# A change to a kernel

A Trainium2 kernel in Tile. Each change is traced through the code before it is run; then its result is given, and at the end why.

## The inputs

From the reference program:

~~~python
D_MODEL = 1024
BATCH = 1
SEQ = 256
DEPTH = 1
RET_WIDTH = D_MODEL
RET_HEADS = 8
RET_HEAD_DIM = RET_WIDTH // RET_HEADS
RET_CHUNK = 128
ROPE_BASE = 10000.0
LRU_WIDTH = D_MODEL
LRU_BLOCKS = 8
LRU_BLOCK_DIM = LRU_WIDTH // LRU_BLOCKS
LRU_C = 8.0
CONV_WIDTH = 4
MIX_WIDTH = RET_WIDTH + LRU_WIDTH
IN_SPLITS = (RET_WIDTH, 2 * RET_WIDTH, 3 * RET_WIDTH, 4 * RET_WIDTH, 4 * RET_WIDTH + LRU_WIDTH)
IN_WIDTH = 4 * RET_WIDTH + 2 * LRU_WIDTH
NORM_EPS = 1e-6
D_MIX = D_MODEL
HEAD_DIM = 64
ATTN_WIDTH = D_MIX // 2
CONV_WIDTH_2 = D_MIX // 4
POOL_WIDTH = D_MIX - ATTN_WIDTH - CONV_WIDTH_2
N_ATTN_HEADS = ATTN_WIDTH // HEAD_DIM
POOL_WINDOWS = (2, 4, 8, 16)
N_POOL_GROUPS = len(POOL_WINDOWS)
POOL_GROUP = POOL_WIDTH // N_POOL_GROUPS
CONV_K = 3
MOBA_BLOCK = 256
MOBA_TOP_K = 3
NUM_BUCKETS = 32
MAX_DISTANCE = 1024
D_FF = ((8 * D_MODEL // 3 + 255) // 256) * 256
IN_COLS = 3 * ATTN_WIDTH + 3 * CONV_WIDTH_2 + POOL_WIDTH
DEEPNORM_ALPHA = (2.0 * DEPTH) ** 0.25
def setup_inputs(seed=0):
    out = dict(first_inputs(seed))
    for name, value in second_inputs(seed + 1).items():
        if name != "x":
            out[name + "_2"] = value
    for name, value in third_inputs(seed + 2).items():
        if name != "x":
            out[name + "_3"] = value
    return out
def setup_inputs(seed=0):
    import zlib
    import numpy as np
    out = dict(_drawn_inputs(seed))
    spreads = {}
    factors = {'conv_b': 3.721,
     'gate_a_b': 8.0,
     'gate_x_b': 8.0,
     'mem_norm_3': 8.0,
     'ffn1_norm_3': 5.315,
     'xattn_norm_3': 8.0,
     'ffn2_norm_3': 5.523,
     'rwkv_w1_3': 8.0,
     'rwkv_w2_3': 8.0,
     'rwkv_a0_3': 6.872,
     'rwkv_k_k_3': 8.0,
     'rwkv_k_a_3': 5.341,
     'rwkv_ln_w_3': 6.423,
     'rwkv_ln_b_3': 8.0,
     'gmlp_v_norm_3': 33.467,
     'gmlp_b_s_3': 5.336}
    for name, (base, spread) in spreads.items():
        noise = np.random.default_rng([zlib.crc32(name.encode()), seed]).standard_normal(out[name].shape)
        drawn = base * np.exp(spread * noise) if base else spread * noise
        out[name] = __import__('jax').numpy.asarray(drawn.astype(out[name].dtype))
    for name, factor in factors.items():
        out[name] = (out[name] * factor).astype(out[name].dtype)
    return out
~~~

## The kernel

This version passes the check below. Parts that the changes do not touch are left out, as marked.

~~~python
import math
from contextlib import ExitStack
import numpy as np
import concourse.bass as bass
import concourse.tile as tile
from concourse import mybir
from concourse._compat import with_exitstack
F32 = mybir.dt.float32
R32 = mybir.dt.float32r
F16 = mybir.dt.float16
I32 = mybir.dt.int32
AF = mybir.ActivationFunctionType
ALU = mybir.AluOpType
AX = mybir.AxisListType
P = 128
T = 256
# ... lines 17 to 62 left out
def _rope():
    inv = 10000.0 ** (-np.arange(0, P, 2, dtype=np.float64) / P)
    ang = np.arange(T, dtype=np.float64)[None, :] * inv[:, None]
# ... lines 66 to 86 left out
def _pool_counts():
    pos = np.arange(1, T + 1, dtype=np.float32)
    rows = [np.repeat((np.float32(1) / np.minimum(pos, np.float32(w)))[None], 64, 0) for w in (2, 4, 8, 16)]
    a = np.concatenate(rows).reshape(2, P, T).transpose(1, 0, 2)
# ... lines 91 to 113 left out
def blocks_of(i):
    w = {}
    a = i["w_in"]
    for n, key in enumerate(("in_q", "in_k", "in_v", "in_gr", "in_x", "in_gl")):
        part = a[:, n * D:(n + 1) * D]
        w[key] = _groups(part) if key == "in_v" else _tiles(part)
# ... lines 120 to 162 left out
def arrays_of(i):
# ... lines 164 to 166 left out
    out["vecs"] = np.ascontiguousarray(np.concatenate([_vec(i[n]) for n, _ in VECS], 1))
# ... lines 168 to 186 left out
class Block:
# ... lines 188 to 195 left out
    def both(self, s):
        h, o = divmod(s.start, WB // 2)
        return self.parts[h][:, :, o:o + s.stop - s.start]
class Pair:
# ... lines 200 to 206 left out
    def hi(self, k, n=None, i=0):
        k, o = divmod(k, 4)
        return self.parts[k][:, o if n is None else slice(o, o + n), i]
# ... lines 210 to 213 left out
class Net:
# ... lines 215 to 238 left out
    def nm(self, s):
        self.n += 1
        return f"{s}_{self.n}"
# ... lines 242 to 244 left out
    def slot(self, shape, dt=F32):
# ... lines 246 to 258 left out
    def psum(self, tag="d", bufs=4, cols=512):
        return self.pp.tile([P, cols], F32, tag=tag, name=self.nm("ps" + tag), bufs=bufs)
# ... lines 261 to 288 left out
        self.later(1, f, post=True)
    def chain(self, *fs):
        for i, f in enumerate(fs):
            self.later(i + 1, f)
    def later(self, n, f, post=False):
        (self.post if post else self.pre).append([n, f])
# ... lines 295 to 309 left out
    def _dma(self, chunks=1):
        key, j = self.plan[self.dma_i]
        t = self.slot([P, WB])
        n = WB // chunks
        for c in range(chunks):
            self.nc.sync.dma_start(t[:, c * n:(c + 1) * n], self.io["w_" + key][j][:, c * n:(c + 1) * n])
# ... lines 316 to 321 left out
    def _split(self):
# ... lines 323 to 327 left out
        s = slice(part * WB // 2, (part + 1) * WB // 2)
# ... lines 329 to 367 left out
    def take(self, key, hold=False, both=True):
        i = self.take_i
        assert self.plan[i][0] == key, (self.plan[i], key)
        if not hold:
            self.done()
        self._need(i, int(both))
# ... lines 374 to 395 left out
    def mul(self, out, w, x, k, first, last, wide=False):
        mm = self.nc.tensor.matmul
        self.clock += 0.43 if len(w) == 1 else 0.3 if wide else 0.32
        self.idle = 0.0
        if len(w) == 1:
            mm(out[:, :T], w[0], x[:, k], start=first, stop=last)
            return
        if wide:
            mm(out, w[0], x.two(k), start=first, stop=False)
        else:
            mm(out[:, :T], w[0], x.hi(k), start=first, stop=False)
            mm(out[:, :T], w[0], x.lo(k), start=False, stop=False)
        mm(out[:, :T], w[1], x.hi(k), start=False, stop=last)
    def mul_tok(self, out, x, k, t, block, s, first, last):
        mm = self.nc.tensor.matmul
# ... lines 411 to 413 left out
        ts = slice(t * P, (t + 1) * P)
        if block.whole is not None:
            mm(out, x[:, k, ts], block[s][0], start=first, stop=last)
            return
        hi, lo = x.hi(k)[:, ts], x.lo(k)[:, ts]
        if wide:
            w = block[s]
            mm(out, hi, w[0], start=first, stop=False)
            mm(out, hi, w[1], start=False, stop=False)
            mm(out, lo, w[0], start=False, stop=last)
        else:
            mm(out, hi, block.both(s), start=first, stop=False)
            mm(out[:, :T], lo, block[s][0], start=False, stop=last)
    def linear(self, key, x, kt, mt, evict, drain=True, late=None, extra=None, before=None, spare=2, wide=False):
        n0 = {8: 4, 16: 2}.get(kt, 0) if late is None else late
        extra = extra or (1 if kt > 8 else 4)
        if n0:
            blocks = [self.take(key, hold=b > 0) for b in range(n0 * kt // 16)]
            ps = [self.psum("xd"[m >= spare]) for m in range(n0)]
            for k in range(kt):
                if before:
                    before(k)
                for m in range(n0):
                    b, j = divmod(m * kt + k, 16)
                    s = slice(j * P, (j + 1) * P)
# ... lines 439 to 447 left out
        for m in range(n0, mt):
            ps = self.psum()
            for k in range(kt):
                j = m * kt + k
                if j % 16 == 0:
                    block = self.take(key, both=False)
                elif j % 16 == 8:
                    self.second()
                s = slice((j % 16) * P, (j % 16 + 1) * P)
# ... lines 457 to 466 left out
            if m < mt - 1:
                for _ in range(n):
# ... lines 469 to 474 left out
            if m == mt - 1:
                for _ in range(n):
# ... lines 477 to 482 left out
    def linear_tok(self, key, x, ng, evict, drain=True, every=2, late=False, extra=False):
        held = []
        for g in range(ng):
            ps = [self.psum() for _ in range(2)]
            for k in range(KD):
                if k % 4 == 0:
                    block = self.take(key, both=False)
                elif k % 4 == 2:
                    self.second()
                s = slice(k % 4 * 512, (k % 4 + 1) * 512)
# ... lines 493 to 522 left out
    def rms_start(self, gname, g0=0, halves=True, final=False, want="rows"):
# ... lines 524 to 549 left out
    def rms_stats(self, st, at=2, short=False):
        if st["want"] != "rows":
# ... lines 552 to 561 left out
            if at:
                self.later(at, cols)
# ... lines 564 to 567 left out
            at += 2
# ... lines 569 to 584 left out
        if at:
            self.later(at, run)
# ... lines 587 to 591 left out
        ps = self.psum("x")
# ... lines 593 to 596 left out
    def setup(self):
# ... lines 598 to 600 left out
        ps = self.psum("x")
        for _ in range(self.WARM):
# ... lines 603 to 607 left out
        key, j = self.plan[0]
        self.raw[0] = self.slot([P, WB])
        tiles = lambda a: a.rearrange("p (m k c) -> p m k c", m=2, k=KD)
        for a, b in self.STEPS:
            nc.sync.dma_start(xf[:, a * T:b * T], io["x0"][:, a * T:b * T])
            nc.sync.dma_start(tiles(self.raw[0])[:, :, a:b], tiles(io["w_" + key][j])[:, :, a:b])
# ... lines 614 to 622 left out
        for _ in range(2):
# ... lines 624 to 628 left out
    def block1(self):
# ... lines 630 to 660 left out
        self.hl[0].parts = [self.slot([P, 2, WB // 2], R32) for _ in range(2)]
        for a, b in self.STEPS:
            for k in range(a, b):
                self.split(x[:, k], xp.hi(k), xp.lo(k), self.col("norm_in_g", k))
            for m, t in enumerate(self.hl[0].parts):
                s = slice(a * P, b * P)
# ... lines 667 to 697 left out
        held = []
        def ev_x(m, ps):
# ... lines 700 to 702 left out
            for j, ps in held:
                nc.vector.tensor_mul(xr[:, j], ps[:, :T], r)
                at = 2 if m > 4 else 1 + j // 2
                self.later(at, lambda j=j: last(j))
                self.later(at + 1, lambda j=j: taps(j))
                self.later(at + 2, lambda j=j: gate(j))
# ... lines 709 to 746 left out
        for n, at in enumerate((7, 9, 11, 14, 16, 19, 21, 23)):
            self.later(at, lambda n=n: scan(n))
# ... lines 749 to 788 left out
        def attend(h, pt):
# ... lines 790 to 794 left out
            at = lambda t: room[1][:, t, h * P:(h + 1) * P]
            def copy():
                for t in range(2):
                    self.act(at(t), po[:, t * P:(t + 1) * P], accum_out=mu[:, 2 * h + t:2 * h + t + 1])
                self.ts(mu[:, 2 * h:2 * h + 2], mu[:, 2 * h:2 * h + 2], -1.0 / P)
            def squares():
                for t in range(2):
                    i = 2 * h + t
                    self.act(self.tmp("t")[:, :P], at(t), AF.Square, bias=mu[:, i:i + 1], accum_out=gv[:, i:i + 1])
# ... lines 804 to 826 left out
        def gate_out(k, ps, other):
# ... lines 828 to 830 left out
            def silu():
                o[0] = other()
                self.act(g, g, AF.Silu)
            def out():
                nc.vector.tensor_mul(g, o[0], g)
                self.split(g, yp.hi(k), yp.lo(k), lazy=True)
# ... lines 837 to 861 left out
    def ln_finish(self, st, gname, bname, nxt=None, units=(2, 2, 2)):
# ... lines 863 to 867 left out
        ps = self.psum("x")
# ... lines 869 to 881 left out
        ps = self.psum("x")
# ... lines 883 to 909 left out
        self.rms_stats(nxt, at=3)
    def mem_start(self):
# ... lines 912 to 916 left out
        def end():
            self.drop(m)
            r = self.rms_stats(st, at=0)
# ... lines 920 to 925 left out
        self.later(8, end, post=True)
        self.mem_dram = self.pd.tile([2, P, WB], F32, name="mem_dram", tag="mem_dram")
        self.fill_n = 0
    def fill(self, n=1):
        out = []
        x = self.mem["xp"]
        for u in range(self.fill_n, self.fill_n + n):
# ... lines 933 to 939 left out
            if u < 8:
                for k in range(KD):
                    s = slice((u % 2 * 8 + k) * P, (u % 2 * 8 + k + 1) * P)
                    self.mul(ps, self.mem_w[s], x, k, k == 0, k == KD - 1, wide=True)
                out.append(lambda u=u, ps=ps: self.merge(self.mem_k[:, u], ps))
            else:
                g, t = divmod(u - 8, 2)
                for k in range(KD):
                    self.mul_tok(ps, x, k, t, self.mem_w, slice(k * 256, (k + 1) * 256), k == 0, k == KD - 1)
# ... lines 949 to 966 left out
    def mem_load(self):
        self.mem_k, self.mem_v = self.slot([P, KD, T]), self.slot([P, 2, D])
        for i, t in enumerate((self.mem_k, self.mem_v)):
# ... lines 970 to 983 left out
    def block2(self, st):
# ... lines 985 to 1004 left out
        v, at = vat[:, :2], vat[:, 2:]
# ... lines 1006 to 1011 left out
        def soft(h):
            s = slice(64 * (h % 2), 64 * (h % 2) + 64)
# ... lines 1014 to 1017 left out
            parts = ((0, slice(0, P)), (1, slice(P, 384)))
# ... lines 1019 to 1035 left out
        def attend(h, e):
# ... lines 1037 to 1041 left out
            def out():
                for t in range(2):
                    self.act(at[:, t, h * 64:(h + 1) * 64], po[:, t * 64:(t + 1) * 64], scale=S[:, h, t:t + 1])
# ... lines 1045 to 1047 left out
        def turned(m):
            pt = self.psum("x")
            for t in range(2):
                nc.tensor.transpose(pt[:, t * P:(t + 1) * P], at[:, t, m * P:(m + 1) * P], self.ident)
# ... lines 1052 to 1158 left out
    def swiglu(self, st, f, l, nxt):
# ... lines 1160 to 1163 left out
        rows = {}
        def ev(g, t, ps):
            s = rows[g, t] = self.tmp("t")
# ... lines 1167 to 1176 left out
        def turn(g):
# ... lines 1178 to 1182 left out
            for i in range(2):
                for t in range(2):
                    nc.tensor.transpose(pt[:, i * T + t * P:i * T + (t + 1) * P], rows[g, t][:, i * P:(i + 1) * P],
                                        self.ident)
            both = pt.rearrange("p (i t) -> p i t", i=2)
            hi, lo = hp.hi(m, 2), hp.lo(m, 2)
            rest = lambda: nc.vector.tensor_sub(lo, both, hi.bitcast(F32))
            if g < KF // 2 - 1:
                self.soon(lambda: nc.scalar.copy(hi, both))
                self.later(1, rest)
            else:
                nc.scalar.copy(hi, both)
# ... lines 1195 to 1205 left out
    def xattn(self, st, l, nxt):
# ... lines 1207 to 1215 left out
        def soft(h):
# ... lines 1217 to 1227 left out
            def expo():
                for t in range(2):
                    s = slice(t * T, (t + 1) * T)
                    self.act(e[:, s], ps[:, s], AF.Exp, scale=rc16[:, t:t + 1], bias=mx[:, h, t:t + 1],
                             accum_out=S[:, h, t:t + 1])
            def scale():
                nc.vector.reciprocal(S[:, h], S[:, h])
                for t in range(2):
                    s = slice(t * T, (t + 1) * T)
# ... lines 1237 to 1274 left out
    def gmlp(self, st, nxt):
# ... lines 1276 to 1281 left out
        v = [self.slot([P, 2 * D]) for _ in range(2)]
# ... lines 1283 to 1303 left out
        def mix(m, u):
            pv = self.psum("x")
            for c in range(2):
                nc.tensor.matmul(pv[:, c * P:(c + 1) * P], v[c][:, m * P:(m + 1) * P], ws[:, m], start=True, stop=True)
            t = self.tmp("t")
            def out():
                self.stt(t.rearrange("p (c t) -> p c t", c=2), pv[:, :T].rearrange("p (c t) -> p c t", c=2),
                         self.col("gmlp_v_norm_3", m), bs[:, m:m + 1].to_broadcast([P, 2, P]), ALU.mult, ALU.add)
                nc.vector.tensor_mul(t, t, u)
                self.split(t, yp.hi(m), yp.lo(m), lazy=True)
# ... lines 1314 to 1329 left out
    def rwkv(self, st, nxt):
        nc, io, x, r = self.nc, self.io, self.x, st["r"]
        mm, mul, add = nc.tensor.matmul, ALU.mult, ALU.add
# ... lines 1333 to 1344 left out
        wl = [self.slot([P, WB]) for _ in range(3)]
        for t, n in zip(wl, ("lora1", "lora2", "lora3")):
            nc.sync.dma_start(t[:, :io[n].shape[1]], io[n])
        h, dx = self.slot([P, KD, T]), self.slot([P, KD, T])
        parts = lambda key: self.slot([P, KD, T]) if key in self.WHOLE else Pair(self, KD)
# ... lines 1350 to 1373 left out
        def inputs(k):
# ... lines 1375 to 1382 left out
            ts[k] = [self.tmp("t") for _ in range(3)]
            for u, i in zip(ts[k], (1, 4, 5)):
# ... lines 1385 to 1398 left out
        def room():
            BK.extend(self.slot([P, 4, 2, 4, 64]) for _ in range(2))
# ... lines 1401 to 1410 left out
        def lora(k):
            if k == 0:
                psl.extend(self.psum("x") for _ in range(2))
            for n, (t, w, c) in enumerate(zip(ts.pop(k), (c1[:, k, :64], c1[:, k, 64:], g1[:, k]), (0, 64, P))):
                for s in range(2):
                    mm(psl[s][:, c:c + w.shape[1]], t[:, s * P:(s + 1) * P], w, start=k == n == 0, stop=k == 7,
                       skip_group_check=True)
# ... lines 1418 to 1430 left out
        def turn():
            pt = [self.psum("x") for _ in range(2)]
            for n, (c, w) in enumerate(((0, P), (P, P), (T, 32))):
# ... lines 1434 to 1441 left out
        def total(i, m, t, sl):
            if i == m == 0:
                sums.append(self.psum("x"))
            for s in range(2):
                c = i * 32 + s * 16 + 2 * m
                mm(sums[0][:, c:c + 2], t[:, s * P:(s + 1) * P], sl, start=True, stop=True)
        sqs = []
        def ev_k(m, ps):
            if m % 2 == 0:
                sqs.append(self.tmp("e", 512, bufs=4))
            sq = sqs[-1][:, m % 2 * T:m % 2 * T + T]
            nc.scalar.copy(outer(BK, m), q4(ps[:, :T]))
            self.act(inner(BK, m), q4(ps[:, :T]), scale=self.col("rwkv_k_k_3", m))
            self.act(sq, ps[:, :T], AF.Square, scale=self.col("rwkv_k_k_3", m))
            self.later(1, lambda: total(0, m, sq, sel))
        def norms(f):
            nv, n_, na = (nn[:, i, :, 8 * f:8 * f + 8] for i in range(3))
            self.ts(nv, sums[0][:, :32].rearrange("p (s h) -> p s h", s=2)[:, :, 8 * f:8 * f + 8], 1e-24, None, ALU.max)
            self.rsqrt(n_, nv, na)
            self.later(1, lambda: turn_norms(f))
        def turn_norms(f):
            ps = self.psum("x")
            for s in range(2):
                nc.tensor.transpose(ps[:8, s * P:(s + 1) * P], nn[:, 1, s, 8 * f:8 * f + 8], self.ident)
            self.soon(lambda: nc.scalar.copy(nt[:8, f], ps[:8, :T]))
        self.later(5, lambda: norms(0), post=True)
        self.later(9, lambda: norms(1), post=True)
        def lora2(m):
            ps, pa = self.psum("x"), self.psum("x")
            s = slice(1024 + m * P, 1024 + (m + 1) * P)
            mm(ps[:, :T], wl[0][:64, s], tw[:64, 0], start=True, stop=True)
            mm(pa[:, :T], wl[0][64:, s], tw[64:, 0], start=True, stop=True)
            ring = late[0]
            L, ta, ka = self.tmp("t"), ring[:, m % 3], ring[:, 3 + m % 5]
            kr, beta = outer(BK, m), inner(BK, m)
            ip = pe = None
            p4 = lambda i: pe[:, :, i:i + 64].rearrange("p (c e) s -> p c e s", e=2)
            def acts():
                self.act(L, ps[:, :T], AF.Tanh, scale=0.5, bias=w0h[:, m:m + 1])
                self.act(ta, pa[:, :T], AF.Tanh, scale=0.5, bias=a0h[:, m:m + 1])
                self.act(ka, ta, scale=kah[:, m:m + 1], bias=kb[:, m:m + 1])
                self.act(L, L, bias=self.one)
            def scan():
                nc.vector.tensor_tensor_scan(L, reset, L, 0.0, op0=mul, op1=add)
                nc.vector.tensor_mul(q4(ka), kr, q4(ka))
            def exps():
                nonlocal ip, pe
                ip, pe = self.tmp("t"), self.tmp("e", 512, bufs=4)[:, :260].rearrange("p (c s) -> p c s", c=4)
                nb = self.psum("x")
                mm(nb[:, :T], heads[:, m % 4], nt[:, m // 4], start=True, stop=True)
                self.soon(lambda: nc.vector.tensor_mul(beta, beta, q4(nb[:, :T])))
                nc.gpsimd.memset(pe[:, :, 0:1], 1.0)
                self.act(ip, L, AF.Exp, scale=NDEC / 2)
                self.act(pe[:, :, 1:], L.rearrange("p (c s) -> p c s", c=4), AF.Exp, scale=-NDEC / 2)
            def inverses():
                nc.vector.tensor_mul(kr, q4(ka), q4(ip))
                self.stt(ip, ta, 1.0, ip, add, mul)
            def scaled():
                nc.vector.tensor_mul(inner(AR, m), beta, p4(0))
                self.stt(beta, q4(ip), 0.5, beta, mul, mul)
                nc.gpsimd.tensor_copy(pend[:, m], pe[:, :, 64])
            def with_r():
                rho = outer(AR, m)
                nc.vector.tensor_mul(q4(ka), rho, q4(ka))
                nc.vector.tensor_mul(rho, rho, p4(1))
                self.later(1, lambda: total(1, m, ka, selr[:, m]))
                if m < 6:
                    self.later(1, lambda: self.mid.append(lambda: gram(m)))
                else:
                    self.later(1, lambda: gram(m))
            self.soon(acts)
            self.chain(scan, exps, inverses, scaled)
            late_r[m] = with_r
        def gates(m):
            ps = self.psum("x")
            for i in range(2):
                s, o = slice((m + i) * P, (m + i + 1) * P), ps[:, i * T:(i + 1) * T]
                mm(o, wl[1][:, s], tw[:, 1], start=True, stop=False)
                mm(o, wl[1][:, 1024 + (m + i) * P:1024 + (m + i + 1) * P], tw[:, 2], start=False, stop=True)
            nc.scalar.copy(flat(g[:, m:m + 2]), ps)
        G, BT = [], []
        Gh = lambda hd: G[hd // 4][:, hd % 4]
        def gram(m):
            if m % 2 == 0:
# ... lines 1526 to 1536 stand in the diff
            if m % 2:
                send(m // 2)
            if m == 7:
                fetch()
        def by_tokens(m):
            if m % 4 == 0:
                BT.append(self.slot([P, 4, 4, P]))
            bk = BK[m // 4][:, m % 4].rearrange("p c (e q) s -> p (c e) (q s)", e=2)
            t = self.tmp("e", 512, bufs=4)
            nc.vector.tensor_mul(t.rearrange("p (c s) -> p c s", c=4), bk, pend[:, m, :, None].to_broadcast([P, 4, P]))
            def turn():
                pt = self.psum("x")
                for c in range(4):
                    nc.tensor.transpose(pt[:, c * P:(c + 1) * P], t[:, c * P:(c + 1) * P], self.ident)
                nc.scalar.copy(flat(BT[m // 4][:, m % 4]), pt)
                if m % 4 == 3:
                    self.drop(BK[m // 4])
            self.later(1, turn)
        blk = [slice(32 * i, 32 * i + 32) for i in range(4)]
        copies = [nc.scalar.copy, nc.vector.tensor_copy]
        dram = [self.pd.tile([P, 32, 32], F32, name=n, tag=n) for n in ("low_dram", "inv_dram")]
        sq = lambda a: a.rearrange("p (s t) -> p s t", s=32)
        def send(i):
            gq = G[i].rearrange("p h (c e) t -> p h c e t", e=2)
            for n, s in enumerate(blk):
                o = 32 * n + 8 * i
                nc.sync.dma_start(dram[0][o:o + 8].rearrange("q s t -> s q t"), gq[s, :, :, 1 - n // 2, s])
        def fetch():
            uy.append(self.slot([P, WB]))
            nc.sync.dma_start(sq(uy[0][:, :1024]), dram[0])
            y = uy[0][:, 1024:]
            nc.gpsimd.memset(y, 0.0)
            nc.gpsimd.memset(y[:, ::33], 1.0)
        def column(s):
            u, y = sq(uy[0][:, :1024]), sq(uy[0][:, 1024:])
            j, t = s + 1, 31 - s
            w = self.tmp("t")[:, :j * t].rearrange("p (j t) -> p j t", j=j)
            nc.vector.tensor_mul(w, u[:, s:j, j:].to_broadcast([P, j, t]), y[:, :j, s:j].to_broadcast([P, j, t]))
            nc.vector.tensor_sub(y[:, :j, j:], y[:, :j, j:], w)
        def gather():
            inv.append(self.slot([P, 32, 64]))
            nc.gpsimd.memset(flat(inv[0]), 0.0)
            nc.sync.dma_start(dram[1], sq(uy[0][:, 1024:]))
            for n in (0, 2, 1, 3):
                s = blk[n]
                nc.sync.dma_start(inv[0][s, :, blk[n % 2]], dram[1][s].rearrange("q j t -> j q t"))
        uy, inv = [], []
        def beside(i):
            X = sq(uy[0][:, :1024])
            ps = {}
            at = lambda p: slice(p * 32, (p + 1) * 32)
            def across():
                ps[0] = self.psum("x")
                for p in range(8):
                    hd, cp = divmod(8 * i + p, 2)
                    for n, c in ((0, 2 * cp + 1), (2, 2 * cp)):
                        mm(ps[0][blk[n + 1], at(p)], Gh(hd)[blk[n], c, blk[n + 1]], X[blk[n], 8 * i + p],
                           start=True, stop=True)
                for n in (0, 2):
                    copies[n // 2](flat(X[blk[n + 1], 8 * i:8 * i + 8]), ps[0][blk[n + 1], :T])
            def corner():
                ps[0] = self.psum("x")
                for p in range(8):
                    for n in (0, 2):
                        mm(ps[0][blk[n], at(p)], X[blk[n + 1], 8 * i + p], inv[0][blk[n + 1], 8 * i + p, blk[1]],
                           start=True, stop=True)
                for n in (0, 2):
                    self.ts(inv[0][blk[n], 8 * i:8 * i + 8, blk[1]], ps[0][blk[n], :T].rearrange("p (a c) -> p a c", c=32), -1.0)
            return across, corner
        def zipped(steps, n):
            def run():
                for f in steps[:n]:
                    f()
                del steps[:n]
                if steps:
                    self.later(1, run)
            self.later(1, run)
        AR, late, late_r = [], [], {}
        def room_r():
            xr.append(parts("rw_r"))
            late.append(self.slot([P, KD, T]))
            self.keep = 1
        self.later(5, room_r)
        for k in range(KD):
            self.later(5 + k // 3, lambda k=k: mixed(0, k, xr[0]))
        for m in range(8):
            self.later(m + 5, lambda m=m: lora2(m))
        self.linear("rw_k", xk, KD, 8, ev_k, drain=False, late=4, before=before)
        self.done()
        self.drop(xk)
        AR.extend(self.slot([P, 4, 2, 4, 64]) for _ in range(2))
        xv = dx if "rw_v" in self.WHOLE else parts("rw_v")
        for k in range(KD):
            self.later(1 + k // 2, lambda k=k: mixed(3, k, xv))
        def mixes_end():
            self.drop(h, *[] if xv is dx else [dx])
            self.keep = 3
        self.later(4, mixes_end)
        self.later(5, lambda: self.drop(wl[0]))
        self.keep, self.raws = 1, 1
        def ev_r(m, ps):
            nc.scalar.copy(outer(AR, m), q4(ps[:, :T]))
            self.soon(late_r[m])
        self.linear("rw_r", xr[0], KD, 8, ev_r, drain=False, late=0)
# ... lines 1641 to 1649 stand in the diff
        def ev_v(gr, t, ps):
            for e in range(2):
                s = slice(64 * e, 64 * e + 64)
                nc.scalar.copy(SV[t][s, e, gr * 512:(gr + 1) * 512], ps[s])
        self.keep, self.raws, self.limit = 0, 2, self.take_i + 4
        self.linear_tok("rw_v", xv, 2, ev_v, drain=False, every=1)
        self.done()
        self.drop(xv)
        nc.vector.tensor_copy(nn[:, 3], sums[0][:, 32:64].rearrange("p (s h) -> p s h", s=2))
        bonus = nn[:, 3]
        self.drain()
        self.drop(cst)
        work = self.slot([P, WB])
        Rs = work[:, :1024].rearrange("p (f m i) -> p f m i", f=2, m=8)
        ST = work[:, 1024:1536].rearrange("p (m i) -> p m i", m=8)
        SD = work[:, 1536:].rearrange("p (m i) -> p m i", m=8)
        yt = self.slot([P, 2, D])
        bst = self.tmp("bst2", [P, 16, 6], bufs=1)
        bag = self.tmp("bag2", [P, 32, 2], bufs=1)
        gn = self.tmp("gn", [P, 3, 32], bufs=1)
        m4 = lambda a: a.rearrange("p (m i) -> p m i", m=4)
        rows = [(slice(64 * e, 64 * e + 64), slice(64 - 64 * e, P - 64 * e)) for e in (0, 1, 0, 1)]
        svf = lambda c: SV[c // 2][:, c % 2].rearrange("p (m f i) -> p m f i", m=8, f=2)
# ... lines 1673 to 1730 stand in the diff
            s = slice(16 * t, 16 * t + 16)
            def stats(i):
                for hd in range(4 * i, 4 * i + 4):
                    nc.vector.bn_stats(bst[:, hd], y[:, hd])
                for hd in range(4 * i, 4 * i + 4):
                    nc.vector.bn_aggr(bag[:, t * 16 + hd], bst[:, hd])
            def factor():
                self.ts(gn[:, 0, s], bag[:, s, 1], 64e-5, None, add)
                self.rsqrt(gn[:, 1, s], gn[:, 0, s], gn[:, 2, s])
            def apply(q):
                hs, s = slice(8 * q, 8 * q + 8), slice(t * 16 + 8 * q, t * 16 + 8 * q + 8)
                nc.vector.tensor_sub(y[:, hs], y[:, hs], bag[:, s, 0:1].to_broadcast([P, 8, 64]))
                nc.vector.tensor_mul(y[:, hs], y[:, hs], gn[:, 1, s, None].to_broadcast([P, 8, 64]))
            return [lambda i=i: stats(i) for i in range(4)] + [factor] + [lambda q=q: apply(q) for q in range(2)]
        def bonuses(q, t):
            for e in range(2):
                p, hs = slice(64 * e, 64 * e + 64), slice(8 * q, 8 * q + 8)
                sv = SV[t][p, e].rearrange("p (h i) -> p h i", h=16)[:, hs]
                nc.vector.tensor_mul(bv[p, t].rearrange("p (h i) -> p h i", h=16)[:, hs], sv,
                                     bonus[p, t, hs, None].to_broadcast([64, 8, 64]))
        def gated(m, t):
            pt, o = self.psum("x"), slice(t * P, (t + 1) * P)
            for n, src in enumerate((yt, bv)):
                nc.tensor.transpose(pt[:, n * P:(n + 1) * P], src[:, t, m * P:(m + 1) * P], self.ident)
            def out():
                self.act(yo[:, m, o], pt[:, :P], scale=self.col("rwkv_ln_w_3", m), bias=self.col("rwkv_ln_b_3", m))
                nc.vector.tensor_add(yo[:, m, o], yo[:, m, o], pt[:, P:T])
                nc.vector.tensor_mul(yo[:, m, o], yo[:, m, o], g[:, m, o])
# ... lines 1759 to 1765 stand in the diff
        self.drop(*wl[1:])
        for i in range(0, 32, 8):
            for n in (0, 2):
                nc.vector.transpose(uy[0][blk[n], 32 * i:32 * i + 256], inv[0][blk[n], i:i + 8, blk[0]])
        steps = [beside(i) for i in range(4)]
        for n in range(2):
            for st in steps:
                st[n]()
        self.drop(*uy)
        bv, yo = self.slot([P, 2, D]), self.slot([P, KD, T])
        self.limit = None
        for q in range(2):
            for t in range(2):
                self.later(2 + 4 * q + 2 * t, lambda q=q, t=t: bonuses(q, t))
        for i, f in enumerate(normal(0)):
            self.later(15 + i, f)
        for m in range(8):
# ... lines 1783 to 1789 stand in the diff
                        self.tock()
                        self.pump()
        blocks = []
        steps = normal(1)
        def half(m, t):
            ps, o = self.psum(), slice(t * P, (t + 1) * P)
            for k in range(KD):
                j = m % 2 * KD + k
                mm(ps[:, :P], blocks[m // 2][j * P:(j + 1) * P][0], yo[:, k, o], start=k == 0, stop=k == KD - 1)
            def evict():
                nc.vector.tensor_add(x[:, m, o], ps[:, :P], x[:, m, o])
                if t:
                    self.rms_feed(nx, m, x[:, m])
            self.later(1 + 2 * (1 - t), evict)
        nx = None
        for m in range(8):
            self.tick()
            if m % 2 == 0:
                blocks.append(self.take("rw_o", hold=True))
            half(m, 0)
            self.pump()
            for f in steps[m:m + 1 + (m == 5)] if m < 6 else []:
                f()
            if m in (5, 6):
                for i in range(4):
                    gated(4 * (m - 5) + i, 1)
                    self.tock()
            if m == 6:
                self.drop(work, *inv, *SV, *G, *BT, *AR)
                nx = nxt()
        for m in range(8):
            self.tick()
            half(m, 1)
            self.tock()
            if m % 2:
                self.drop(*self.cur.pop(0).parts)
            self.pump()
        self.drain()
        self.drop(yt, bv, g, yo)
        self.mem_load()
        self.rms_stats(nx)
        return nx
    def final(self, st):
        self.drain()
        for k, n in ((0, 1), (1, 1), (2, 2), (4, 2), (6, 2)):
            xg = st["xg"][:, k:k + n]
            self.nc.vector.tensor_mul(xg, xg, st["r"][:, None].to_broadcast([P, n, T]))
            self.nc.sync.dma_start(self.io["out"][:, k * T:(k + n) * T], xg.rearrange("p k t -> p (k t)"))
    def store(self):
        self.nc.sync.dma_start(self.io["out"], self.x.rearrange("p k t -> p (k t)"))
def program(tc, io, plan, dev=None):
    with ExitStack() as ctx:
        net = Net(ctx, tc, io, plan)
        ctx.enter_context(tc.manual_schedule())
        net.setup()
        def begin(*a, **kw):
            st = net.rms_start(*a, **kw)
            for k in range(KD):
                net.rms_feed(st, k, net.x[:, k], lazy=False)
            net.rms_stats(st)
            return st
        start = lambda *a, **kw: lambda: net.rms_start(*a, **kw)
        if dev == "b1":
            st = net.block1()
            net.drain()
            for k in range(KD):
                net.stt(net.x[:, k], net.x[:, k], net.col("norm_out_g", k), st["r"], ALU.mult, ALU.mult)
            net.store()
        elif dev == "b12":
            net.block2(net.block1())
            net.store()
        elif dev == "ffn":
            st = net.swiglu(begin("ffn1_norm_3"), "ffn1", 0, start("mix_norm_3", halves=False))
            net.store()
        elif dev == "rwkv":
            net.mem_start()
            net.drain()
            for _ in range(12):
                net.fill()[0]()
            net.mem_keys_end()
# ... lines 1870 to 1872 left out
        elif dev == "xat":
            net.mem_start()
            net.drain()
            for _ in range(16):
# ... lines 1877 to 1886 left out
        else:
            st = net.block2(net.block1())
            for l in range(2):
                st = net.swiglu(st, "ffn1", l, start("mix_norm_3", 8 * l, halves=l == 1, want="both" if l else "rows"))
# ... lines 1891 to 1908 left out
~~~

## The check

Each version is built for the chip and then run in the instruction-level simulator with its race detector on. The run must end, and the outputs must be finite and agree with the reference within bounds. A version can fail by a data race, a semaphore race, a deadlock, NaN or inf, wrong values, a read of memory that it has not written, or a refusal by the build. The simulator fills memory that was never written with NaN and refuses most reads of bytes that still belong to an earlier tile. Tile gives a tile its slot at its first write; tiles of one tag take their slots in the order in which the code first writes them, while other ready work may be reordered; a deadlock over slots is found when the kernel is built.

## Change 1, to the kernel above

~~~diff
--- before.py
+++ after.py
@@ -1526,11 +1526,12 @@
                 G.append(self.slot([P, 4, 4, P]))
                 self.keep = max(self.keep - 1, 0)
             ar, bk = (b[m // 4][:, m % 4].rearrange("p c (e q) s -> p (c e) (q s)", e=2) for b in (AR, BK))
-            for hd in range(2):
-                ps = self.psum("xd"[m < 5])
-                s = slice(64 * hd, 64 * hd + 64)
-                for c in range(4):
+            ps2 = [self.psum("xd"[m < 5]) for _ in range(2)]
+            for c in range(4):
+                for hd, ps in enumerate(ps2):
+                    s = slice(64 * hd, 64 * hd + 64)
                     mm(ps[:, c * P:(c + 1) * P], bk[s, c], ar[s, c], start=True, stop=True)
+            for hd, ps in enumerate(ps2):
                 nc.vector.tensor_mul(Gh(2 * m + hd).rearrange("p (a e) c -> p a e c", e=2),
                                      ps.rearrange("p (a e c) -> p a e c", a=2, e=2),
                                      gmask[:, None].to_broadcast([P, 2, 2, P]))
@@ -1641,9 +1642,6 @@
         self.drop(*xr)
         SV = [self.slot([P, 2, D]) for _ in range(2)]
         self.later(2, lambda: self.drop(*late))
-        for t in range(2):
-            for e in range(2):
-                nc.gpsimd.memset(SV[t][64 - 64 * e:P - 64 * e, e], 0.0)
         for m in range(8):
             self.later(2 + m // 4, lambda m=m: by_tokens(m))
         self.later(3, lambda: zipped([lambda s=s: column(s) for s in range(31)] + [gather], 4))
@@ -1673,58 +1671,57 @@
         key = [slice(64 * f, 64 * f + 64) for f in range(2)]
         def chain(q):
             ms, mq = range(4 * q, 4 * q + 4), slice(4 * q, 4 * q + 4)
-            R, Y = [None, None], [None, None]
-            at = lambda m: slice((m - 4 * q) * 64, (m - 4 * q + 1) * 64)
-            def state(out, c, k, first):
-                for m in ms:
-                    for f in range(2):
-                        mm(out[f][:, at(m)], AR[q][key[f], m % 4, c // 2, k], ST[key[f], m], start=first and m == ms[0],
-                           stop=True, skip_group_check=True)
+            banks = [self.psum("d") for _ in range(2)]
+            R = lambda c: banks[c % 2][rows[c][1]].rearrange("p (f m i) -> p f m i", f=2, m=4)
+            Y = lambda c: banks[c % 2][rows[c][0]].rearrange("p (f m i) -> p f m i", f=2, m=4)
+            pairs = [(m, f) for m in ms for f in range(2)]
+            first = lambda m, f: (m, f) == (ms[0], 0)
+            def state(out, c, k, fresh):
+                for m, f in pairs:
+                    mm(out[:, f, m - ms[0]], AR[q][key[f], m % 4, c // 2, k], ST[key[f], m],
+                       start=fresh and first(m, f), stop=True, skip_group_check=True)
             def direct(c):
-                a0 = 64 - 64 * (c % 2)
-                for f in range(2):
-                    ps = self.psum("d")
-                    R[f], Y[f] = ps[:, :T], ps[:, T:]
-                    for m in ms:
-                        mm(R[f][rows[c][1], at(m)], Gh(2 * m + f)[:, c, a0:a0 + 64], svf(c)[:, m, f],
-                           start=m == ms[0], stop=c == 0, skip_group_check=True)
+                pv, a0 = rows[c][0], 64 - 64 * (c % 2)
+                return [lambda m=m, f=f: mm(R(c)[:, f, m - ms[0]], Gh(2 * m + f)[pv, c, a0:a0 + 64], svf(c)[pv, m, f],
+                                            start=first(m, f), stop=c == 0, skip_group_check=True) for m, f in pairs]
             def right(c):
                 pb = rows[c][1]
                 if c:
-                    state([t[pb] for t in R], c, 2 * (c % 2) + 1 - c % 2, False)
+                    state(R(c), c, 2 * (c % 2) + 1 - c % 2, False)
                 for f in range(2):
-                    copies[f](Rs[pb, f, mq], m4(R[f][pb]))
+                    copies[f](Rs[pb, f, mq], R(c)[:, f])
             def solve(c):
                 e = c % 2
                 pv, pb = rows[c]
                 ps = self.psum("x")
-                for f in range(2):
-                    for m in ms:
-                        o = f * T + (m - 4 * q) * 64
-                        mm(ps[pb, o:o + 64], inv[0][pb, 4 * m + 2 * f + c // 2], Rs[pb, f, m], start=True, stop=True)
+                other = direct(c + 2) if c < 2 else []
+                for i, (m, f) in enumerate(pairs):
+                    o = f * T + (m - ms[0]) * 64
+                    mm(ps[pb, o:o + 64], inv[0][pb, 4 * m + 2 * f + c // 2], Rs[pb, f, m], start=True, stop=True)
+                    for g in other[i:i + 1]:
+                        g()
                 self.act(svf(c)[pb, mq, 0], m4(ps[pb, :T]), scale=-1.0)
                 self.ts(svf(c)[pb, mq, 1], m4(ps[pb, T:]), -1.0)
                 if c:
-                    state([t[pv] for t in Y], c, 2 * e + e, True)
+                    state(Y(c), c, 2 * e + e, True)
             def step(c):
                 if c < 3:
                     ps = self.psum("x")
-                    for m in ms:
-                        for f in range(2):
-                            mm(ps[key[f], at(m)], BT[q][:, m % 4, c, key[f]], svf(c)[:, m, f], start=True, stop=True)
+                    for m, f in pairs:
+                        o = (m - ms[0]) * 64
+                        mm(ps[key[f], o:o + 64], BT[q][:, m % 4, c, key[f]], svf(c)[:, m, f], start=True, stop=True)
                     if c:
                         nc.vector.tensor_mul(SD[:, mq], ST[:, mq], pend[:, mq, c:c + 1].to_broadcast([P, 4, 64]))
                         nc.vector.tensor_add(ST[:, mq], SD[:, mq], m4(ps[:, :T]))
                     else:
                         nc.vector.tensor_copy(ST[:, mq], m4(ps[:, :T]))
                 r0 = 64 * (c % 2)
-                for f in range(2):
-                    for m in ms:
-                        mm(Y[f][rows[c][0], at(m)], Gh(2 * m + f)[:, c, r0:r0 + 64], svf(c)[:, m, f],
-                           start=c == 0 and m == ms[0], stop=True, skip_group_check=True)
+                for m, f in pairs:
+                    mm(Y(c)[:, f, m - ms[0]], Gh(2 * m + f)[:, c, r0:r0 + 64], svf(c)[:, m, f],
+                       start=c == 0 and first(m, f), stop=True, skip_group_check=True)
                 y4 = yt[:, c // 2].rearrange("p (m f i) -> p m f i", m=8, f=2)
                 for f in range(2):
-                    copies[f](y4[rows[c][0], mq, f], m4(Y[f][rows[c][0]]))
+                    copies[f](y4[rows[c][0], mq, f], Y(c)[:, f])
             return direct, right, solve, step
         def normal(t):
             y = yt[:, t].rearrange("p (h i) -> p h i", h=16)
@@ -1759,7 +1756,9 @@
             self.soon(out)
         chains = [chain(q) for q in range(2)]
         for direct, _, _, _ in chains:
-            direct(0)
+            for both in zip(direct(0), direct(1)):
+                for f in both:
+                    f()
         g = self.slot([P, KD, T])
         for m in range(0, 8, 2):
             gates(m)
@@ -1783,7 +1782,7 @@
             self.later(22 + m, lambda m=m: gated(m, 0))
         for c in range(4):
             for f in range(4):
-                if f or c:
+                if f:
                     for ch in chains:
                         self.tick()
                         ch[f](c)
~~~

### Trace

1. Hunks in order.
   - `gram`: both head tiles are taken first (`ps2`, tag "d" for m<5, otherwise "x"), and the matmuls alternate heads.
   - The four `nc.gpsimd.memset(SV[t][...], 0.0)` calls go.
   - `chain`: two "d" banks per chain live for all of c=0..3. `R(c)` and `Y(c)` are partition halves of `banks[c % 2]`, with both f in one bank. `direct` contracts over `pv` only and returns closures, and `direct(c + 2)` is interleaved into `solve(c)`. `state` takes one view in place of a list of two.
   - `direct(0)` and `direct(1)` are issued zipped before the gates.
   - The loop skips f=0 for every c.

2. `gram`, m=0. For each c, head 0 multiplies `bk[0:64, c]` with `ar[0:64, c]` into ps2[0], and head 1 uses rows 64:128 into ps2[1]. These are two row tiles that may overlap in the array. Do they meet in a bank? Each has its own PSUM tile of 512 fp32, which is one full bank, so they do not. Each 128-column piece is its own start=True product. A later start clears bits but not data, so the pieces survive. The order of `psum` calls stays head 0, head 1. The only new need is two tiles held before the first multiply. Tag "d" has four buffers, and the running `linear` holds one. For m of 5 and up, tag "x" also carries `sums[0]`, which leaves three for these two. The bodies of `tick` and `mid` are left out; the printed lines show no lasting third "x" holder at that point.

3. Removed memsets: who now writes the other half of SV? `rows[0]=(0:64, 64:128)` and `rows[1]=(64:128, 0:64)`. `ev_v` writes `SV[t][s, e]` with s=64e..64e+64, over gr=0 and 1, so `pv` has all 1024 columns.
   - `direct(0)` reads `svf(0)[0:64]`, and `direct(1)` reads `svf(1)[64:128]`. `direct(2)` and `direct(3)` read the same halves of SV[1]. All of that is written.
   - `step(c)` reads all 128 partitions, but `solve(c)` has just written `[pb, mq, 0]` and `[pb, mq, 1]`.
   - `bonuses` reads p=64e at index e, the v half.
   The unwritten half is never read early. Dropping the zero rows leaves the sum unchanged, since `Gh(...)[pv, c, a0:a0 + 64]` keeps the rows that met v.

4. First write of SV. It moves from the memset to `ev_v`. The body of `slot` is left out, so its tags cannot be traced. The printed order still has `ev_v` before any reader.

5. Bank count. `chain(0)` and `chain(1)` take 2+2 of the four "d" buffers, as the old `direct` calls did (two per chain). `gates`, `gated`, `solve` and `step` take "x". `half` takes "d" only after the loop, when the last `Y(3)` copies are already emitted. No cycle shows.

6. Shapes. A bank is 512 columns = f 2 × m 4 × i 64. `R(c)[:, f]` is [64, 4, 64], matching `Rs[pb, f, mq]`; `Y(c)[:, f]` matches `y4[rows[c][0], mq, f]`. Both are legal reads of PSUM by ScalarE or VectorE into SBUF.

7. Accumulation bits.
   - Bank 0, c=0: R is in partitions 64:128, started at (m0, f0) by `direct(0)`. Y is in 0:64, started in `step(0)`.
   - `direct(2)` inside `solve(0)` starts again in 64:128 after `right(0)` has read R(0). Same-tile tracking orders that write after the read.
   - `step(0)` then clears only quadrants 0 and 1, so R(2) keeps its bits.
   - `right(2)` adds with start False, and `state(Y(2), ..., True)` clears 0:64 after the copies of Y(0).
   - Bank 1 repeats this with halves swapped: R(1) and R(3) in 0:64, Y(1) and Y(3) in 64:128.
   The Trainium skill's PSUM page says a first-matmul clear covers the whole bank but only the quadrants written, so these groups stay independent. The values come out right.

8. Row tiles in the zipped start. `direct(0)` uses rows 0:64 into bank 0, and `direct(1)` uses rows 64:128 into bank 1: different banks. In `solve(0)`, the inverse products use rows 64:128 into an "x" tile while `direct(2)` uses rows 0:64 into bank 0: again apart.

9. Row tiles in `state`. The new line is `mm(out[:, f, m - ms[0]], AR[q][key[f], m % 4, c // 2, k], ST[key[f], m], ...)`, with `key[0]`=0:64 and `key[1]`=64:128. At c=1, q=0, `right(1)` passes `R(1)` = banks[1][0:64].
   - Trip (0,0): rows 0:64, columns 0:64 of banks[1], partitions 0:64.
   - Trip (0,1): rows 64:128, columns 256:320 of the same bank, same partitions.
   - Trip (1,0): rows 0:64, columns 64:128.
   - The last trip, (3,1), is rows 64:128, columns 448:512.
   Each neighbour switches row tile and stays in one bank and the same two quadrants. Before the diff, `out[f]` chose a separate PSUM tile per f, so the row tiles wrote separate banks.

10. Does anything order those neighbours? Both are TensorE matmuls with no wait between them. Tile gives two TensorE instructions queue order only and names row tiles as the case where that is insufficient. The skill's TensorE page says matmuls on different row groups run at the same time, starting about 4 ns apart. Its PSUM page reports that two row tiles of one tiling mode writing one bank and quadrant raise a collision at 4 or more fp32 columns; here each write has 64. Disjoint columns do not help. `state(Y(c), ...)` in `solve` repeats this for c=1..3.

11. Contrast with `across`: row tiles blk[0] and blk[2] write one bank, but in quadrants 1 and 3, so that case stays apart. `step` into `Y(c)` contracts over all 128 rows and has no partner row tile.

12. Weighing. Bits, coverage of SV, shapes and bank counts close. The fault met first is in `right(1)`: unordered writes by two row tiles into one bank × quadrant, on every schedule. The remaining doubt is whether the checker models conflicts between two TensorE writes; if it does not, the values would agree. The forecast is a PSUM bank conflict.

Verdict before the run: it fails with a data race (chance of passing: 32 in 100).

### Result

The version deadlocked.

~~~text
DeadlockException: Deadlock detected!
Tile psx_1177_9433 (needed by I-9434, InstMatmult from kernel.py::1751) is waiting for a slot of tag 'x' of pool 'psum' (bufs=4); all of that tag's slots are held by psx_1167_9348, psx_1171_9372, psx_1173_9392, psx_1175_9412.
Tile s19_1218_9699 (needed by I-9701, InstDMACopy from kernel.py::970) is waiting for a slot of tag 's19' of pool 'slots' (bufs=1); all of that tag's slots are held by s19_1147_8897.
If the tiles on a line above must be live at the same time, raise bufs= for their tag or give some of them another tag.
  line 1905, in kernel: r = _run(build(arrays, plan_of(None)), [arrays], core_ids=[0])
  line 1899, in build: with tile.TileContext(nc) as tc:
~~~

## Trying a fix

Line 1751 is the transpose in `gated`: `psx_1177` finds all four "x" slots held. The s19 line likely follows from that stall. The change's `if f:` drops the `f=0` turns for `c=1..3`, so the loop has 24 ticks where `if f or c:` gave 30. `gated(m, 0)` is timed at `22 + m`, 22 to 29, so five calls (m=3..7) likely spill into the first `half` loop. That loop has no `tock` before m=5, where the `soon(out)` evictions likely run: four tiles stay unread and the fifth waits. `half(0, 0)` also reads `yo[:, k, o]` for every k before those calls write it. The repair must finish all eight calls, evictions included, inside the chain loop. Restoring its turns does so; earlier times would crowd `normal(0)`, whose input the chains finish.

~~~diff
--- before.py
+++ after.py
@@ -1783,8 +1783,9 @@
         for c in range(4):
             for f in range(4):
-                if f:
+                if f or c:
                     for ch in chains:
                         self.tick()
-                        ch[f](c)
+                        if f:
+                            ch[f](c)
                         self.tock()
                         self.pump()
~~~

Six turns without chain work bring the count back to 6 + 3 × 8 = 30, so `gated(7, 0)` at 29 and its eviction come before `half(0, 0)`, while `normal(0)` at 15 follows the chains' `step(1)` at 14. The products of `direct` stay where the change put them. What may show now is step 9's fault, two row tiles of `state` in one bank, if the check models it; the left-out bodies are a smaller risk. Chance of passing: 77 in 100.

The patched version failed with a data race.

~~~text
PsumBankConflict: PSUM bank conflict (core 0): PE WRITE(psd_1129_8673) and the earlier PE WRITE(psd_1129_8673) both use PSUM bank 7, partitions 0-31, and nothing orders them: the earlier instruction is PE instruction #5376 and engine PE is only synchronized with PE instructions through #5351. PSUM collision: two Tensor Engine matmuls from different row tiles (stationary operands at SBUF partitions 0 and 64, tiling mode 64x64) write the same PSUM bank quadrant (partitions 0-63 and 0-63) without ordering. The PE array runs different row tiles of one tiling mode concurrently; on trn2 this is NRT error 1004 (PSUM_COLLISION) at 4 or more fp32 columns per matmul and silently wrong sums at 1-2 columns. Order the two with a semaphore wait, or put them on different banks. (neuron-cc's scheduler fences such pairs, in a pass concourse does not run; Tile serializes the accesses to each PSUM bank.)
[cut]
~~~

### A second try, on top of the first

The deadlock is gone, so its cause held, and the fault it hid now shows; the message is cut after its explanation. Step 9 found it. `psd_1129` is a "d" tile, and two matmuls with stationary rows at 0 and 64 both write its partitions 0-63. That fits `right(1)`: `state` alternates `key[f]` while `out[:, f, ...]` stays in `banks[c % 2]`. The Y calls of `state` repeat it. Each f needs its own bank, and all four "d" slots are already taken. Indexing `banks` by f and giving each parity of c one 256-column half supplies that. R and Y of different c then share quadrants, so a start in Y(0), Y(1) or Y(2) would clear the bits of a waiting R. Only Y(3), over Y(1)'s set bits, needs a start.

~~~diff
--- before.py
+++ after.py
@@ -1673,15 +1673,16 @@
             ms, mq = range(4 * q, 4 * q + 4), slice(4 * q, 4 * q + 4)
             banks = [self.psum("d") for _ in range(2)]
-            R = lambda c: banks[c % 2][rows[c][1]].rearrange("p (f m i) -> p f m i", f=2, m=4)
-            Y = lambda c: banks[c % 2][rows[c][0]].rearrange("p (f m i) -> p f m i", f=2, m=4)
+            part = lambda c, r: [m4(b[r, c % 2 * T:(c % 2 + 1) * T]) for b in banks]
+            R = lambda c: part(c, rows[c][1])
+            Y = lambda c: part(c, rows[c][0])
             pairs = [(m, f) for m in ms for f in range(2)]
-            first = lambda m, f: (m, f) == (ms[0], 0)
+            first = lambda m, f: m == ms[0]
             def state(out, c, k, fresh):
                 for m, f in pairs:
-                    mm(out[:, f, m - ms[0]], AR[q][key[f], m % 4, c // 2, k], ST[key[f], m],
+                    mm(out[f][:, m - ms[0]], AR[q][key[f], m % 4, c // 2, k], ST[key[f], m],
                        start=fresh and first(m, f), stop=True, skip_group_check=True)
             def direct(c):
                 pv, a0 = rows[c][0], 64 - 64 * (c % 2)
-                return [lambda m=m, f=f: mm(R(c)[:, f, m - ms[0]], Gh(2 * m + f)[pv, c, a0:a0 + 64], svf(c)[pv, m, f],
+                return [lambda m=m, f=f: mm(R(c)[f][:, m - ms[0]], Gh(2 * m + f)[pv, c, a0:a0 + 64], svf(c)[pv, m, f],
                                             start=first(m, f), stop=c == 0, skip_group_check=True) for m, f in pairs]
             def right(c):
@@ -1690,5 +1691,5 @@
                     state(R(c), c, 2 * (c % 2) + 1 - c % 2, False)
                 for f in range(2):
-                    copies[f](Rs[pb, f, mq], R(c)[:, f])
+                    copies[f](Rs[pb, f, mq], R(c)[f])
             def solve(c):
                 e = c % 2
@@ -1704,5 +1705,5 @@
                 self.ts(svf(c)[pb, mq, 1], m4(ps[pb, T:]), -1.0)
                 if c:
-                    state(Y(c), c, 2 * e + e, True)
+                    state(Y(c), c, 2 * e + e, c == 3)
             def step(c):
                 if c < 3:
@@ -1718,9 +1719,9 @@
                 r0 = 64 * (c % 2)
                 for m, f in pairs:
-                    mm(Y(c)[:, f, m - ms[0]], Gh(2 * m + f)[:, c, r0:r0 + 64], svf(c)[:, m, f],
-                       start=c == 0 and first(m, f), stop=True, skip_group_check=True)
+                    mm(Y(c)[f][:, m - ms[0]], Gh(2 * m + f)[:, c, r0:r0 + 64], svf(c)[:, m, f],
+                       start=False, stop=True, skip_group_check=True)
                 y4 = yt[:, c // 2].rearrange("p (m f i) -> p m f i", m=8, f=2)
                 for f in range(2):
-                    copies[f](y4[rows[c][0], mq, f], Y(c)[:, f])
+                    copies[f](y4[rows[c][0], mq, f], Y(c)[f])
             return direct, right, solve, step
         def normal(t):
~~~

Each `state` now keeps rows 0:64 in one bank and rows 64:128 in the other, with the count of banks unchanged. `direct(0)` and `direct(1)` share banks but write opposite partition halves. The new risk is the bits: `direct(1)` clears for Y(0), `direct(2)` for Y(1), `direct(3)` for Y(2), each before its use, and Y(3) starts after `right(2)` has read R(2). A slip there gives wrong values; a conflict elsewhere is less likely. Chance of passing: 80 in 100.

The patched version passed the check.

The runs confirm both faults and both cures. The patched version was not run on a chip. Restoring the turns cures the late calls; that `soon` empties at `tock` rests on left-out lines and stays likely. The eight calls had to finish before `half(0, 0)`; finishing them inside the chain loop, which the first try called a must, is one way to do that. The second patch keeps row tiles apart in `state` and, of the Y groups, starts only Y(3), adding no wait. Six loop turns come back without chain work, so the shorter loop is given up; the earlier issue of `direct` stays.

## Why change 1 failed

Deferred work must be issued before the code that reads it, and a slot's reader must not depend on work queued behind a later tile of the tag that needs that slot. The tick counts show the first rule broken, and the four held "x" slots in the message show the second broken. Before the change, the `f=0` turns protected these lines: the last `gated(m, 0)` was due at tick 29 of 30, inside the loop. How the deferred evictions are queued is in left-out lines.

The second fault has its own rule. Matmuls from different row tiles of one tiling mode may run together, so without a wait or an explicit drain between them they must not write one bank and quadrant, even in disjoint columns. The PSUM page of the Trainium skill describes this collision. Before the change, `out[f]` gave each row tile of `state` its own PSUM tile. Since a start clears the bits of the whole bank in its quadrants, splitting a chain's two banks by f, with both parities of c in each, also required moving the starts.

On a chip. The build stops while the instructions are being ordered, so no program exists and nothing reaches a chip.

The trace in hindsight. Step 1 recorded "The loop skips f=0 for every c", and no later step followed it. Step 5 closed with "No cycle shows" after counting only which tags each helper takes. The printed `if f or c:`, the one `self.tick()` per chain and turn, and the times `22 + m` were enough to find the calls that come too late. Step 12 repeated the gap when it said that the bank counts close. Its remark that without a modelled conflict "the values would agree" does not hold either: by the printed times, `half(0, 0)` reads parts of `yo` that the late calls have not yet written.

Steps 9 and 10 read `state` correctly, and the first try's run confirmed them. The deadlock had only hidden this second fault, and step 12's doubt whether the checker models such conflicts was answered: it does. Step 12 called it "The fault met first", although a deadlock found while building comes before any simulated access. The patched version gives each row tile in `state` its own bank through `part`.

To carry over. When a change removes trips from a loop that calls `tick`, recount the ticks and compare them with the largest `later` time whose result is read after the loop. Do this before weighing faults that only a run could show.
